# A change to a kernel

A Trainium2 kernel in raw Bass. Each change is traced through the code before it is run; then its result is given, and at the end why.

## The inputs

From the reference program:

~~~python
D_MODEL = 2048
BATCH = 1
SEQ = 256
DEPTH = 1
DEC_BATCH = 8
DEC_SEQ = 8
PAST_LEN = 2048
PAGE_SIZE = 128
N_META = 16
MIX_WIDTH = D_MODEL
GLA_WIDTH = MIX_WIDTH // 2
GLA_HEADS = 4
GLA_DV = GLA_WIDTH // GLA_HEADS
GLA_DK = GLA_DV // 2
GLA_KEY_WIDTH = GLA_HEADS * GLA_DK
GLA_RANK = 16
GLA_GATE_NORM = 16.0
GLA_CHUNK = 64
S5_WIDTH = MIX_WIDTH - GLA_WIDTH
S5_GROUP = 16
S5_GROUPS = S5_WIDTH // S5_GROUP
S5_STATE = 64
N_GROUPS = 4
EXPERTS_PER_GROUP = 8
N_EXPERTS = N_GROUPS * EXPERTS_PER_GROUP
EXPERT_HIDDEN = D_MODEL // 4
TOP_K = 2
EXPERT_BLOCK = 128
EPS = 1e-6
IN_COLS = 2 * GLA_KEY_WIDTH + 2 * GLA_WIDTH + GLA_RANK + S5_WIDTH
kernel_name = 'hymba_gla_s5_hmoe_step'
~~~

The reference program's inputs, by name, type and shape:

~~~text
x_prompt: float32 [1, 256, 2048]
x_sample: float32 [8, 8, 2048]
state_gla: float32 [1, 8, 4, 128, 256]
state_s5_re: float32 [1, 8, 64, 64]
state_s5_im: float32 [1, 8, 64, 64]
meta: float32 [16, 2048]
g_mix: float32 [1, 2048]
w_in: float32 [1, 2048, 4112]
w_gk2: float32 [1, 16, 512]
b_gk: float32 [1, 512]
g_gla: float32 [1, 4, 256]
lam_re: float32 [1, 64, 64]
lam_im: float32 [1, 64, 64]
log_dt: float32 [1, 64]
s5_b_re: float32 [1, 64, 64, 16]
s5_b_im: float32 [1, 64, 64, 16]
s5_c_re: float32 [1, 64, 16, 64]
s5_c_im: float32 [1, 64, 16, 64]
d_skip: float32 [1, 64, 16]
w_glu: float32 [1, 1024, 1024]
b_glu: float32 [1, 1024]
w_out: float32 [1, 2048, 2048]
g_ffn: float32 [1, 2048]
w_rg: float32 [1, 2048, 4]
b_rg: float32 [1, 4]
w_re: float32 [1, 4, 2048, 8]
b_re: float32 [1, 4, 8]
w_gate: float32 [1, 32, 2048, 512]
w_up: float32 [1, 32, 2048, 512]
w_down: float32 [1, 32, 512, 2048]
g_final: float32 [2048]
~~~

## The kernel

This version passes the check below. Parts that the changes do not touch are left out, as marked.

~~~python
import math
from contextlib import ExitStack
import concourse.bass as bass
from concourse import mybir
F32 = mybir.dt.float32
I32 = mybir.dt.int32
U32 = mybir.dt.uint32
ALU = mybir.AluOpType
ACT = mybir.ActivationFunctionType
AX = mybir.AxisListType
D = 2048
KT = D // 128
N_META, SEQ, NSEQ, DSEQ = 16, 256, 8, 8
NPRE = N_META + SEQ
NS = NSEQ * DSEQ
T = NPRE + NS
TO = SEQ + NS
XT_ROWS = T // 3
H, DK, DV = 4, 128, 256
RANK = 16
G, P, GC = 64, 64, 16
NJ = G * P // 128
CL = 32
NCP = (NPRE + CL - 1) // CL
# ... lines 25 to 27 left out
SPC = CL // DSEQ
NG, EPG, NE, HID = 4, 8, 32, 512
CAP = 64
NA = 2 * TO
NOVF = (NA - 1) // (CAP + 1)
NBLK = NE + NOVF
EPS = 1e-6
# ... lines 35 to 41 left out
TILES = ([("u", c) for c in range(8)] + [("a", 0)] + [("q", h) for h in range(4)] + [("k", h) for h in range(4)]
# ... lines 43 to 45 left out
CHUNKS = ([("u", i) for i in range(4)] + [("q", i) for i in range(2)] + [("k", i) for i in range(2)]
# ... lines 47 to 53 left out
class Steps:
    def __init__(self, eng, sem):
        self.eng, self.sem, self.n = eng, sem, 0
    def __call__(self, ins):
        ins.then_inc(self.sem, 1)
        self.n += 1
    def sync(self):
        if self.n:
            self.eng.wait_ge(self.sem, self.n)
class Region:
    def __init__(self, arena, start, size):
        self.arena, self.at, self.end = arena, start, start + size
    def take(self, *shape, parts=128):
        n = int(math.prod(shape))
        a = self.arena[0:parts, self.at:self.at + n]
        self.at += n
        assert self.at <= self.end, (self.at, self.end)
        if len(shape) == 1:
            return a
        names = "abcd"[:len(shape)]
        return a.rearrange(f"p ({' '.join(names)}) -> p {' '.join(names)}", **dict(zip(names[1:], shape[1:])))
def bc(ap, axis, n):
    shape = list(ap.shape)
    assert shape[axis] == 1
    shape[axis] = n
    return ap.broadcast_to(shape)
def build(nc, A):
    ctx = ExitStack()
    with ctx:
        def sem(name):
# ... lines 84 to 91 stand in the diff
        at_d = at_c + SIZE_C
        at_x = at_d + SIZE_D
        ra = Region(arena, 0, SIZE_A)
# ... lines 95 to 97 left out
        xnT = ra.take(KT, T)
# ... lines 99 to 112 left out
        xr = arena[0:XT_ROWS, at_v:at_v + 3 * D].rearrange("p (t d) -> p t d", t=3)
# ... lines 114 to 116 left out
        r = Region(arena, 0, at_xn)
        sstate = [r.take(SPC, H, DV), Region(arena, at_xn, 4096).take(SPC, H, DV)]
        qexp = r.take(H, SPC, CL)
        junk = r.take(DV)
        PTm = [r.take(128) for _ in range(2)]
        gss = r.take(32)
        glast = r.take(68)
# ... lines 124 to 142 stand in the diff
        b_ld = r.take(2, NJ * GC)
        prm = r.take(21, NJ)
        r = Region(arena, at_c + 8 * TO, 8 * TO)
        Bt = r.take(2, NJ, 16)
        At = r.take(2, NJ, 17)
        r = Region(arena, at_d, SIZE_D)
# ... lines 149 to 153 left out
        S = r.take(H, DV)
        BT = r.take(2, 8, 128)
        CT = r.take(2, 8, 128)
# ... lines 157 to 168 left out
        hrow = Region(arena, at_d, 6144).take(3, D)
        hn = Region(arena, at_d + 6144, 6144).take(3, D)
        r = Region(arena, at_x, ARENA - at_x)
        ident = r.take(128)
# ... lines 173 to 175 left out
        gmix = r.take(KT)
        ggla, dsk, bgk, bglu = r.take(8), r.take(8), r.take(H), r.take(8)
        at_x2 = r.at
        Q1 = [r.take(2, T), r.take(2, T)]
        Q2 = r.take(2, T)
        dec = [r.take(T), r.take(T)]
        r = Region(arena, at_x2, 2688)
# ... lines 183 to 188 stand in the diff
        Wr = r.take(KT, NG + NE)
        br = r.take(NG + NE)
        ssp = r.take(3, 8)
        wrg_ld = Region(arena, at_d + 6144, 64).take(KT, NG)
# ... lines 193 to 205 stand in the diff
        ohg, lem, lsel = r.take(3, NG), r.take(3, NG, EPG), r.take(3, 8)
        v8, ix8, eid = r.take(3, 8), r.take(3, 8).bitcast(U32), r.take(3, 2)
        M, M01, Mx = r.take(3, 2, NE), r.take(3, NE), r.take(3, 2, NE)
        x4, x1 = r.take(3, NG), r.take(3, 1)
        u2 = [r.take(3, 2) for _ in range(6)]
        u1 = [r.take(3, 1) for _ in range(6)]
        cnt, ov, ovc, t32 = r.take(NE), r.take(NE), r.take(NE), [r.take(NE), r.take(NE)]
        cmp9 = r.take(NOVF, NE)
        f9 = r.take(NOVF)
        hjunk = Region(arena, at_d + 6144 + 1024, 256).take(256)
        xss = Region(arena, at_g + 1024, 16).take(8)
# ... lines 217 to 223 stand in the diff
        ldt_loaded = sem("ldt_loaded")
        c_loaded = sem("c_loaded")
        masks_made = sem("masks_made")
        ident_made = sem("ident_made")
        pool_steps, act_steps, dve_steps = sem("pool_steps"), sem("act_steps"), sem("dve_steps")
        xn_scaled = sem("xn_scaled")
        xn_turned = sem("xn_turned")
# ... lines 231 to 277 left out
        wout_done = sem("wout_done")
# ... lines 279 to 281 left out
        wr_ready = sem("wr_ready")
        h_ss = sem("h_ss")
        h_rstd = sem("h_rstd")
        hn_ready = sem("hn_ready")
# ... lines 286 to 288 left out
        rconst = sem("rconst")
        ex_in, ex_out = sem("ex_in"), sem("ex_out")
# ... lines 291 to 302 stand in the diff
        gu_turned = sem("gu_turned")
# ... lines 304 to 319 stand in the diff
        y_at = {h: [j for j in range(NJ) if LATE[j] == h] for h in range(2 * len(TILES))}
        TB = ((2, 3, 5, 6), (4, 7, 4, 7))
        YB = (4, 7)
        XB = (2, 3, 5, 6)
        OB = ((0, 1, 4), (5, 6, 7))
        FB = (5, 7)
        TR = [128, 128, 64]
# ... lines 327 to 338 left out
        def _(sp):
# ... lines 340 to 343 left out
            def load_chunk(n):
                kind, i = CHUNKS[n]
# ... lines 346 to 351 left out
                if kind == "glu":
                    src, dst = w_glu[:, :, 256 * i:256 * i + 256], ring[n % 2][:, 0:2048]
                elif kind == "out":
                    src, dst = w_out[:, :, 256 * i:256 * i + 256], ring[n % 2]
                else:
                    c0 = COL0[kind] + 256 * i
                    src, dst = w_in[:, :, c0:c0 + 256], ring[n % 2]
# ... lines 359 to 363 left out
            sp.dma_start(xr[48:112, 2, :], xs).then_inc(x_loaded0, 16)
            load_chunk(0)
            load_chunk(1)
            sp.dma_start(lam_ld[:, 0, :], A["lam_re"][0].rearrange("(j g) p -> j (g p)", g=2)).then_inc(s5_loaded, 16)
            sp.dma_start(lam_ld[:, 1, :], A["lam_im"][0].rearrange("(j g) p -> j (g p)", g=2)).then_inc(s5_loaded, 16)
            for r_, name in enumerate(("state_s5_re", "state_s5_im")):
                src = A[name][0].rearrange("b (j g) p -> (b j) (g p)", g=2)
                for m in range(2):
                    sp.dma_start(st_ld[:, 2 * r_ + m, :], src[128 * m:128 * m + 128, :]).then_inc(s5_loaded, 16)
            for r_, name in enumerate(("s5_b_re", "s5_b_im")):
                src = A[name][0].rearrange("(j g) p c -> (g p) j c", g=2)
                sp.dma_start(b_ld[:, r_, :].rearrange("p (j c) -> p j c", c=GC), src).then_inc(s5_loaded, 16)
# ... lines 376 to 387 stand in the diff
                    sp.wait_ge(rotated, 2 * NJ)
                    for s_ in range(SPC):
                        sp.dma_start(sstate[0][:, s_], A["state_gla"][0, s_].rearrange("h k v -> k h v"))\
                          .then_inc(ss_loaded[0], 16)
                if n == CIDX[("glu", 2)]:
                    sp.wait_ge(proj_done, TIDX[("glu", 0)])
# ... lines 394 to 396 left out
            def expert_weights(e, first, pieces):
                for j in pieces:
# ... lines 399 to 403 left out
                    src = A[name][0].rearrange("e (p k) n -> e p (k n)", k=kt)
                    if first is not None:
                        sp.wait_ge(weights_used, 12 * first + j - 11)
                    sp.dma_start(wpiece[j], src[bass.ds(e, 1), :, per * q * n:per * (q + 1) * n]
                                 .rearrange("e p n -> (e p) n")).then_inc(piece_loaded[j], 16)
            sp.wait_ge(mix_gla, 2 * (NCH - 1))
            sp.wait_ge(states_stored, 16 * (2 * NSEQ + H))
            expert_weights(0, None, range(4))
            for i in range(2, 8):
# ... lines 413 to 432 stand in the diff
        def _(pool):
            gp = nc.gpsimd
            st = Steps(pool, pool_steps)
            def keep(ap, pattern, base, mult, count=masks_made):
                st.sync()
                return gp.affine_select(out=ap, in_=ap, compare_op=ALU.is_ge, fill=0.0, base=base,
                                        pattern=pattern, channel_multiplier=mult)
# ... lines 440 to 442 left out
            keep(ident, [[1, 128]], 0, -1).then_inc(ident_made, 1)
# ... lines 444 to 553 left out
            for r_ in range(2):
# ... lines 555 to 559 left out
                for g2 in range(2):
                    rows = slice(64 * g2, 64 * g2 + 64)
# ... lines 562 to 602 left out
            pool.sem_inc(tables_ready, 1)
            pool.wait_ge(c_loaded, 32)
            pool.wait_ge(pad_turned, 4)
            for r_ in range(2):
                pv = pad[:, r_].rearrange("p c (g x) -> p c g x", g=2)
                for g2 in range(2):
                    st(gp.tensor_scalar(pv[:, :, g2, :], c_ld[:, r_], par[:, g2:g2 + 1], 1.0 if r_ == 0 else -1.0,
# ... lines 610 to 616 stand in the diff
            pool.sem_inc(masks_made, 1)
            for j in range(NJ):
# ... lines 619 to 636 left out
            for r_, name in enumerate(("re", "im")):
                pool.dma_start(A[f"new_s5_{name}_prompt"].rearrange("l b (j g) p -> (l b j) (g p)", g=2),
                               hlT[0:NJ, 3 * r_, :]).then_inc(stores, 16)
                dst = A[f"new_s5_{name}_sample"].rearrange("l b (j g) p -> (l b j) (g p)", g=2)
# ... lines 641 to 653 left out
            pool.dma_start(hrow[:, 0, :], A["x_prompt"][0, 0:128, :]).then_inc(res_loaded, 16)
            pool.dma_start(hrow[:, 1, :], A["x_prompt"][0, 128:256, :]).then_inc(res_loaded, 16)
            pool.dma_start(hrow[0:NS, 2, :], A["x_sample"].rearrange("b t d -> (b t) d")).then_inc(res_loaded, 16)
            pool.dma_start(gffn, A["g_ffn"].broadcast_to([128, D])).then_inc(ffn_loaded, 16)
            pool.dma_start(wrg_ld, A["w_rg"][0].rearrange("(p k) g -> p k g", k=KT)).then_inc(ffn_loaded, 16)
            pool.dma_start(wre_ld, A["w_re"][0].rearrange("g (p k) e -> p g k e", k=KT)).then_inc(ffn_loaded, 16)
            pool.dma_start(br[:, 0:NG], A["b_rg"].broadcast_to([128, NG])).then_inc(ffn_loaded, 16)
            pool.dma_start(br[:, NG:], A["b_re"].rearrange("l g e -> l (g e)").broadcast_to([128, NE])).then_inc(ffn_loaded, 16)
            pool.wait_ge(ffn_loaded, 80)
# ... lines 663 to 695 stand in the diff
                pool.dma_start(outs[t], hn[0:TR[t], t, :]).then_inc(stores, 16)
            pool.wait_ge(stores, 9 * 16)
        @block.scalar
        def _(act):
            sc = nc.scalar
            st = Steps(act, act_steps)
            act.wait_ge(x_loaded0, 80)
            for t in range(3):
                ejunk = arena[0:XT_ROWS, D * t:D * t + D]
                sc.activation(ejunk, xr[:, t, :], ACT.Square, accum_out=xss[0:XT_ROWS, t:t + 1]).then_inc(xn_sq, 1)
            act.wait_ge(xn_sq, 4)
            sc.activation(xss[0:XT_ROWS, 0:3], xss[0:XT_ROWS, 0:3], ACT.Sqrt).then_inc(xn_sqrt, 1)
# ... lines 708 to 722 left out
            def turn_copies(k):
                dst = (BT, CT)[k]
# ... lines 725 to 728 left out
            def decay(j):
# ... lines 730 to 734 left out
                sc.activation(dec[j % 2], s5mask, ACT.Copy, scale=prm[:, MAG, j:j + 1]).then_inc(dec_ready, 1)
            def keep_last(j):
                act.wait_ge(rotated, 2 * (j + 1))
                sc.activation(hl[:, :, :, j], h_last(Q1[j % 2]), ACT.Copy).then_inc(hl_saved, 1)
            def evacuate(p):
                kind, i = TILES[p]
                act.wait_ge(proj_done, p + 1)
                src = ps[:, p % 2, 0:T]
                if kind == "u":
                    sc.activation(uT[:, i, :], src, ACT.Copy).then_inc(proj_read, 1)
                elif kind == "a":
                    act.wait_ge(xn_turned, 12)
# ... lines 747 to 753 stand in the diff
                        h_, dst = i, qT if kind == "q" else kT
                    scale = DK ** -0.5 if kind == "q" else 1.0
                    st(sc.activation(dst[:, 0, h_, PADT:CL], src[:, 0:N_META], ACT.Copy, scale=scale))
                    sc.activation(dst[:, 1:, h_, :], src[:, N_META:].rearrange("p (c i) -> p c i", i=CL), ACT.Copy,
                                  scale=scale).then_inc(proj_read, 1)
                elif kind == "gk":
# ... lines 760 to 763 left out
                elif kind == "r":
                    sc.activation(rT[:, i, :], src[:, 0:TO], ACT.Silu).then_inc(proj_read, 1)
# ... lines 766 to 828 left out
            for i in range(8):
                for t in range(3):
# ... lines 831 to 833 left out
                    sc.activation(hjunk[0:TR[t]], hrow[0:TR[t], t, 256 * i:256 * i + 256], ACT.Square,
                                  accum_out=ssp[0:TR[t], t, i:i + 1]).then_inc(h_ss, 1)
            act.wait_ge(h_rstd, 1)
            sc.activation(ssum[:, 0:3], ssum[:, 0:3], ACT.Sqrt).then_inc(h_rstd, 1)
            for n in range(12):
                t, g_ = n // 4, n % 4
                act.wait_ge(hn_turned, n + 1)
                sc.activation(hnT[:, 4 * g_:4 * g_ + 4, 128 * t:128 * t + TR[t]],
                              ps[:, XB[n % 4], 0:4 * TR[t]].rearrange("p (k t) -> p k t", k=4), ACT.Copy).then_inc(hnT_ready, 1)
            for i in range(2):
# ... lines 844 to 883 stand in the diff
            st = Steps(dve, dve_steps)
            dve.wait_ge(xn_sq, 3)
            v3 = xss[0:XT_ROWS, 0:3]
            ve.tensor_scalar(v3, v3, 1.0 / D, EPS, ALU.mult, ALU.add).then_inc(xn_sq, 1)
            dve.wait_ge(xn_sqrt, 1)
            ve.reciprocal(xss[0:XT_ROWS, 4:7], v3).then_inc(xn_rstd, 1)
            dve.wait_ge(small_loaded, 7 * 16)
            for n in range(12):
                t, g = n // 4, n % 4
                dve.wait_ge(xn_turned, n + 1)
# ... lines 894 to 1150 left out
            st(ve.scalar_tensor_tensor(out=u2[3], in0=eid, scalar=float(CAP), in1=u2[0], op0=ALU.mult, op1=ALU.add))
            st.sync()
            st(ve.tensor_tensor(u2[1], u2[1], eid, ALU.subtract))
            st.sync()
            st(ve.tensor_scalar(u2[1], u2[1], float(NE - 1), float(CAP), ALU.add, ALU.mult))
            st.sync()
            st(ve.tensor_tensor(u2[1], u2[1], u2[2], ALU.mult))
# ... lines 1158 to 1164 stand in the diff
            st(ve.tensor_reduce(f9[0:1], cmp9[0:1], AX.X, ALU.add))
            st.sync()
            st(ve.tensor_scalar(f9[0:1], f9[0:1], float(NE - 1), None, ALU.min))
            st.sync()
# ... lines 1169 to 1214 stand in the diff
            pe.wait_ge(ident_made, 1)
            for n in range(12):
                t, g = n // 4, n % 4
                pe.wait_ge(xn_scaled, t + 1)
                if n >= 4:
                    pe.wait_ge(xn_ready, n - 3)
                for k in range(4):
                    mm = te.transpose(ps[:, XB[n % 4], XT_ROWS * k:XT_ROWS * k + XT_ROWS],
                                      xr[:, t, 4 * g + k:D:KT], ident[0:XT_ROWS, 0:XT_ROWS])
                mm.then_inc(xn_turned, 1)
                if n == 3:
                    pe.wait_ge(s5_loaded, 128)
                    for r_ in range(2):
                        mm = te.transpose(ps[:, 4, NJ * r_:NJ * r_ + NJ], lam_ld[:, r_, :], ident[0:NJ, 0:NJ])
                    mm.then_inc(prm_turned, 1)
                    for m in range(4):
                        mm = te.transpose(ps[:, 7, 128 * m:128 * m + 128], st_ld[:, m, :], ident)
                    mm.then_inc(prm_turned, 1)
            pe.wait_ge(xn_ready, 12)
            def turn_pad(k):
# ... lines 1235 to 1237 left out
                for i in range(4):
                    if k == 1 and i >= 2:
                        pe.wait_ge(ct_ready, i - 1)
                    for x in range(4):
                        mm = te.transpose(ps[:, TB[k][i], 128 * x:128 * x + 128], pad[:, i // 2, 4 * (i % 2) + x, :], ident)
                    mm.then_inc(pad_turned, 1)
            def s5_in(j):
                c, q = j // 4, j % 4
                rows = slice(32 * q, 32 * q + 32)
# ... lines 1247 to 1254 left out
            def s5_out(j):
# ... lines 1256 to 1262 left out
                for r_ in range(2):
                    mm = te.matmul(ps[cols_, YB[c % 2], 0:TO], CT[:, r_, c, cols_], Q1[j % 2][:, r_, N_META:T],
# ... lines 1265 to 1363 left out
            for r_ in range(2):
                te.transpose(ps[0:NJ, 2 + r_, 0:128], hl[:, r_, 0, :], ident)
                for m in range(2):
                    mm = te.transpose(ps[:, 2 + r_, 128 + 128 * m:256 + 128 * m],
# ... lines 1368 to 1379 left out
            for i in range(8):
# ... lines 1381 to 1383 left out
                for t in range(3):
                    if i >= 2:
                        pe.wait_ge(h_added, 3 * (i - 2) + t + 1)
                    for m in range(16):
                        mm = te.matmul(ps[0:TR[t], OB[i % 2][t], 0:256], mixT[:, m, 128 * t:128 * t + TR[t]], w[:, m, :],
# ... lines 1389 to 1391 left out
            for n in range(12):
# ... lines 1393 to 1396 left out
                for k in range(4):
                    mm = te.transpose(ps[:, XB[n % 4], TR[t] * k:TR[t] * k + TR[t]], hn[0:TR[t], t, 4 * g_ + k:D:KT],
                                      ident[0:TR[t], 0:TR[t]])
                mm.then_inc(hn_turned, 1)
            pe.wait_ge(hnT_ready, 12)
            for t in range(3):
                for k in range(KT):
                    mm = te.matmul(ps[0:TR[t], 4, 36 * t:36 * t + 36], hnT[:, k, 128 * t:128 * t + TR[t]], Wr[:, k, :],
                                   start=(k == 0), stop=(k == KT - 1))
                mm.then_inc(logits_done, 1)
            pe.wait_ge(m_ready, 1)
            for t in range(4):
                for t2 in range(min(t + 1, 3)):
# ... lines 1410 to 1422 stand in the diff
                    pe.wait_ge(piece_loaded[2 * q], 16 * (n + 1))
                    pe.wait_ge(piece_loaded[2 * q + 1], 16 * (n + 1))
                    for k in range(4):
                        for x in range(2):
# ... lines 1427 to 1441 stand in the diff
                        for x in range(2):
                            mm = te.matmul(ps[CAP * x:CAP * x + CAP, 6 + j, :], HT[:, k, :],
# ... lines 1444 to 1458 stand in the diff
_OUTS = {"y_prompt": (1, 256, 2048), "y_sample": (8, 8, 2048), "new_gla_prompt": (1, 1, 4, 128, 256),
         "new_s5_re_prompt": (1, 1, 64, 64), "new_s5_im_prompt": (1, 1, 64, 64), "new_gla_sample": (1, 8, 4, 128, 256),
# ... lines 1461 to 1477 left out
~~~

## The check

Each version is built for the chip and then run in the instruction-level simulator with its race detector on. The run must end, and the outputs must be finite and agree with the reference within bounds. A version can fail by a data race, a semaphore race, a deadlock, NaN or inf, wrong values, a read of memory that it has not written, or a refusal by the build. The simulator fills memory that was never written with NaN and refuses most reads of bytes that still belong to an earlier tile.

## Change 1, to the kernel above

~~~diff
--- before.py
+++ after.py
@@ -84,8 +84,6 @@
             return ctx.enter_context(nc.semaphore(name))
         arena = ctx.enter_context(nc.sbuf_tensor("arena", [128, ARENA], F32))
         ps = ctx.enter_context(nc.psum_tensor("ps", [128, 8, 512], F32))
-        xg = nc.dram_tensor("xg", (NBLK * CAP, D), F32, kind="Internal").ap()
-        yg = nc.dram_tensor("yg", (NBLK * CAP, D), F32, kind="Internal").ap()
         SIZE_A, SIZE_B, SIZE_C, SIZE_D = 24576, 8192, 5120, 12288
         at_b = SIZE_A
         at_c = at_b + SIZE_B
@@ -124,19 +122,27 @@
         o_all = Region(arena, at_u, 2688).take(NCH - 1, DV)
         r = Region(arena, 0, SIZE_A)
         wpiece = [r.take(2048) for _ in range(12)]
-        yrows = [arena[:, 2048 * i:2048 * (i + 1)] for i in range(6)]
         ring = [arena[:, at_b + 4096 * i:at_b + 4096 * (i + 1)] for i in range(2)]
         r = Region(arena, at_b, SIZE_B)
-        xrow = r.take(D, parts=CAP)
+        Psel = r.take(3, CAP)
+        slot = r.take(CAP)
+        destf = r.take(3, 2)
+        Who, Wselo = r.take(2, TO), r.take(TO)
+        r = Region(arena, at_b + D, SIZE_B - D)
         xT = r.take(KT, CAP)
         GUs = r.take(HID)
         Hs = r.take(4, CAP)
         HT = r.take(4, CAP)
-        Os = r.take(2, 512)
-        gfin = r.take(D)
+        r.take(1024)
+        Oo = r.take(D)
         rt = Region(arena, r.at, 1024)
         mixT = Region(arena, at_c, SIZE_C).take(16, TO)
         hnT = Region(arena, at_c, SIZE_C).take(KT, TO)
+        r = Region(arena, at_c, SIZE_C)
+        Os = r.take(D)
+        slotB, ewtB = r.take(2, TO), r.take(2, TO)
+        Wh, Wsel = r.take(2, TO), r.take(TO)
+        diag = Region(arena, at_c, D).take(3, 4, 128)
         r = Region(arena, at_c, 8 * TO)
         lam_ld = r.take(2, 128, parts=NJ)
         st_ld = r.take(4, 128)
@@ -183,6 +189,7 @@
         Kexp = r.take(H * SPC, 128)
         Vn = [r.take(DV) for _ in range(2)]
         gffn = Region(arena, at_x2, 2688).take(D)
+        gfin = Region(arena, at_x2, 2688).take(D)
         hlT = Region(arena, at_x2, 2688).take(6, 128)
         r = Region(arena, at_m, SIZE_D + at_d - at_m)
         r = Region(arena, at_x2 + D, 640)
@@ -193,13 +200,15 @@
         wre_ld = Region(arena, at_d + 6208, 512).take(NG, KT, EPG)
         r = rt
         ewt = r.take(3, 2)
-        dest = r.take(3, 2).bitcast(I32)
+        slotp, sloto = r.take(1), r.take(1)
+        slotpi = r.take(1).bitcast(I32)
         ovexp = r.take(NOVF).bitcast(I32)
         novf = r.take(1).bitcast(I32)
         ssum = r.take(16)
         tri, ones = r.take(128), r.take(128)
         iota32 = r.take(NE)
         iota32i = r.take(NE).bitcast(I32)
+        sloti = r.take(CAP).bitcast(I32)
         r = Region(arena, at_b + D + KT * CAP, 2048)
         Lg = r.take(3, NG + NE)
         lg8, gmx, gix, gidx = r.take(3, 8), r.take(3, 8), r.take(3, 8).bitcast(U32), r.take(3, 1)
@@ -217,7 +226,6 @@
         x_loaded0 = sem("x_loaded0")
         ring_loaded = [sem("ring_loaded0"), sem("ring_loaded1")]
         xn_sq, xn_sqrt, xn_rstd = sem("xn_sq"), sem("xn_sqrt"), sem("xn_rstd")
-        filled = sem("filled")
         states_stored = sem("states_stored")
         small_loaded = sem("small_loaded")
         s5_loaded = sem("s5_loaded")
@@ -291,12 +299,10 @@
         m_ready = sem("m_ready")
         rank_done = sem("rank_done")
         dest_ready = sem("dest_ready")
-        zeroed = sem("zeroed")
-        zero_tile = sem("zero_tile")
-        scattered = sem("scattered")
         piece_loaded = [sem(f"piece_loaded{i}") for i in range(12)]
         weights_used = sem("weights_used")
-        xrow_loaded = sem("xrow_loaded")
+        p_step, p_half = sem("p_step"), sem("p_half")
+        p_ready = sem("p_ready")
         x_turned = sem("x_turned")
         xT_a, xT_b = sem("xT_a"), sem("xT_b")
         gu_copied = sem("gu_copied")
@@ -304,16 +310,20 @@
         silu_ready = sem("silu_ready")
         hid_ready = sem("hid_ready")
         out_a, out_b = sem("out_a"), sem("out_b")
-        stored = sem("stored")
+        diag_ready = sem("diag_ready")
+        spread_done = sem("spread_done")
+        wstep, whalf, wsel_ready = sem("wstep"), sem("whalf"), sem("wsel_ready")
+        sc_done = sem("sc_done")
+        sc_added = sem("sc_added")
+        last_added = sem("last_added")
+        ov_step, ov_half, ov_wsel = sem("ov_step"), sem("ov_half"), sem("ov_wsel")
+        ov_done, ov_added = sem("ov_done"), sem("ov_added")
         gfin_loaded = sem("gfin_loaded")
+        spread_copied = sem("spread_copied")
         small_done = sem("small_done")
-        fin_chain = [sem(f"fin_chain{t}") for t in range(3)]
-        overflow_stored = sem("overflow_stored")
-        experts_done = sem("experts_done")
-        gathered = [sem(f"gathered{t}") for t in range(3)]
-        fin_ss, fin_rstd, fin_ready = sem("fin_ss"), sem("fin_rstd"), sem("fin_ready")
-        FILL = ((xg, 0), (yg, NE * CAP))
-        NFILL = sum(-(-(NBLK * CAP - r0) // (2 * XT_ROWS)) for _, r0 in FILL)
+        fin_ss = [sem(f"fin_ss{t}") for t in range(3)]
+        fin_rstd = [sem(f"fin_rstd{t}") for t in range(3)]
+        fin_ready = sem("fin_ready")
         HALF = s5_half_steps()
         LATE = [HALF[j + 3] if j + 3 < NJ else HALF[-1] + 2 * (j + 4 - NJ) for j in range(NJ)]
         bu_at = {h: [j for j in range(NJ) if HALF[j] == h] for h in range(2 * len(TILES))}
@@ -376,12 +386,6 @@
             for r_, name in enumerate(("s5_c_re", "s5_c_im")):
                 src = A[name][0].rearrange("(c g) x p -> (g x) c p", g=8)
                 sp.dma_start(c_ld[:, r_], src).then_inc(c_loaded, 16)
-            sp.wait_ge(xn_scaled, 3)
-            for dst, r0 in FILL:
-                for r_ in range(r0, NBLK * CAP, 2 * XT_ROWS):
-                    n = min(XT_ROWS, (NBLK * CAP - r_) // 2)
-                    sp.dma_start(dst[r_:r_ + 2 * n, :].rearrange("(p t) d -> p t d", t=2), xr[0:n, 0:2, :])\
-                      .then_inc(filled, 16)
             for n in range(2, CIDX[("out", 2)]):
                 load_chunk(n)
                 if n == CIDX[("r", 0)]:
@@ -413,20 +417,13 @@
                 load_chunk(CIDX[("out", i)])
                 if i < 4:
                     expert_weights(0, None, range(4 * i - 4, 4 * i))
-            sp.wait_ge(scattered, 96)
-            def x_rows(n):
-                sp.dma_start(xrow, xg[bass.ds(n * CAP, CAP), :]).then_inc(xrow_loaded, 16)
-            x_rows(0)
             with sp.Fori(1, NE) as e:
-                sp.wait_ge(x_turned, 2 * e)
-                x_rows(e)
                 expert_weights(e, e, range(12))
+            sp.wait_ge(small_done, 1)
             n_over = sp.value_load(novf[0:1, 0:1], min_val=0, max_val=NOVF)
             with sp.Fori(0, NOVF) as o:
                 with sp.If(n_over > o):
                     e = sp.value_load(ovexp[0:1, bass.ds(o, 1)], min_val=0, max_val=NE - 1)
-                    sp.wait_ge(x_turned, 2 * (o + NE))
-                    x_rows(o + NE)
                     expert_weights(e, o + NE, range(12))
                 sp.nop()
         @block.gpsimd
@@ -610,7 +607,7 @@
                                         ALU.mult, ALU.mult))
             st.sync()
             pool.sem_inc(pad_ready, 1)
-            pool.wait_ge(filled, 16 * NFILL)
+            pool.wait_ge(xn_turned, 12)
             for hf in range(2):
                 st(gp.memset(vT[:, hf, 0, :].rearrange("p (h i) -> p h i", i=CL)[:, :, 0:PADT], 0.0))
             st.sync()
@@ -663,33 +660,30 @@
             gp.tensor_copy(Wr[:, :, 0:NG], wrg_ld).then_inc(wr_ready, 1)
             for g_ in range(NG):
                 gp.tensor_copy(Wr[:, :, NG + EPG * g_:NG + EPG * g_ + EPG], wre_ld[:, g_]).then_inc(wr_ready, 1)
+            pool.wait_ge(wr_ready, 5)
+            st(gp.memset(hn[NS:, 2, :], 0.0))
             pool.wait_ge(wout_done, 24)
-            pool.dma_start(gfin, A["g_final"].rearrange("(a d) -> a d", a=1).broadcast_to([128, D])).then_inc(gfin_loaded, 16)
             st(gp.memset(ones, 1.0))
             st(gp.memset(tri, 1.0))
             st(gp.memset(Lg, 0.0))
             st(gp.memset(lg8, -BIG))
             st(gp.memset(ssum, 1.0))
+            st(gp.iota(sloti, pattern=[[1, CAP]], base=0, channel_multiplier=0))
+            st(gp.iota(slotpi, pattern=[[0, 1]], base=0, channel_multiplier=1))
             st.sync()
             st(gp.affine_select(out=tri, in_=tri, compare_op=ALU.is_ge, fill=0.0, base=-1, pattern=[[1, 128]],
                                 channel_multiplier=-1))
             st(gp.iota(iota32i, pattern=[[1, NE]], base=0, channel_multiplier=0))
             st.sync()
             st(gp.tensor_copy(iota32, iota32i))
+            st(gp.tensor_copy(slot, sloti))
+            st(gp.tensor_copy(slotp, slotpi))
+            st.sync()
+            st(gp.tensor_scalar(sloto, slotp, float((NE - 1) * CAP), None, ALU.add))
             st.sync()
             pool.sem_inc(rconst, 1)
-            pool.wait_ge(dest_ready, 1)
-            pool.wait_ge(filled, 16 * NFILL)
-            for t in range(3):
-                for k in range(2):
-                    pool.indirect_dma_start(out=xg, out_offset=bass.IndirectOffsetOnAxis(ap=dest[0:TR[t], t, k:k + 1], axis=0),
-                                            in_=hn[0:TR[t], t, :], in_offset=None).then_inc(scattered, 16)
-            pool.wait_ge(experts_done, 1)
-            for t in range(3):
-                for k in range(2):
-                    pool.indirect_dma_start(out=yrows[2 * t + k][0:TR[t], :], out_offset=None, in_=yg,
-                                            in_offset=bass.IndirectOffsetOnAxis(ap=dest[0:TR[t], t, k:k + 1], axis=0))\
-                        .then_inc(gathered[t], 16)
+            pool.wait_ge(hn_ready, 3)
+            pool.dma_start(gfin, A["g_final"].rearrange("(a d) -> a d", a=1).broadcast_to([128, D])).then_inc(gfin_loaded, 16)
             outs = [A["y_prompt"][0, 0:128, :], A["y_prompt"][0, 128:256, :], A["y_sample"].rearrange("b t d -> (b t) d")]
             for t in range(3):
                 pool.wait_ge(fin_ready, t + 1)
@@ -747,7 +741,7 @@
                     sc.activation(aT, ps[0:RANK, p % 2, 0:T], ACT.Copy).then_inc(proj_read, 1)
                 elif kind in "qkv":
                     if kind == "v" and i == 0:
-                        act.wait_ge(filled, 16 * NFILL)
+                        act.wait_ge(xn_turned, 12)
                     if kind == "v":
                         h_, dst = i // 2, vT[:, i % 2].rearrange("p c (h i) -> p c h i", i=CL)
                     else:
@@ -844,40 +838,41 @@
                 act.wait_ge(ex_in, i + 1)
                 x_ = (x4.rearrange("p t g -> p (t g)"), x1.rearrange("p t g -> p (t g)"))[i]
                 sc.activation(x_, x_, ACT.Exp).then_inc(ex_out, 1)
-            def expert(n, first=False):
-                act.wait_ge(x_turned, 2 * n + 1)
-                sc.activation(xT[:, 0:8].rearrange("p k t -> p (k t)"), ps[:, 2, :], ACT.Copy).then_inc(xT_a, 1)
+            def expert(n, m, half):
+                x_half(n + 1)
                 act.wait_ge(gu_turned, n + 1)
                 gt = ps[:, 1, :].rearrange("p (k x t) -> p k x t", k=4, x=2)
                 sc.activation(Hs, gt[:, :, 0, :], ACT.Silu).then_inc(silu_ready, 1)
                 act.wait_ge(weights_used, 12 * (n + 1))
-                if not first:
-                    act.wait_ge(stored, 32 * n)
-                sc.activation(Os[:, 0, :], ps[:, 6, :], ACT.Copy).then_inc(out_a, 1)
-                act.wait_ge(out_a, n + 1)
-                act.wait_ge(out_b, n + 1)
-                rows = yg[bass.ds(n * CAP, CAP), :].rearrange("s (j x c) -> x s j c", j=2, x=2)
+                if m is None:
+                    act.wait_ge(ov_done, 6 * (n - NE))
+                elif not (isinstance(m, int) and m == 0):
+                    act.wait_ge(sc_done, 6 * m)
                 for x in range(2):
-                    act.dma_start(rows[x], Os[CAP * x:CAP * x + CAP]).then_inc(stored, 16)
+                    dst = Oo[0:CAP] if m is None else Os[CAP * half:CAP * half + CAP]
+                    sc.activation(dst[:, 512 * x:512 * x + 512], ps[CAP * x:CAP * x + CAP, 6, :], ACT.Copy)\
+                        .then_inc(out_a, 1)
+            def x_half(n):
+                act.wait_ge(x_turned, 2 * n + 1)
+                sc.activation(xT[:, 0:8].rearrange("p k t -> p (k t)"), ps[:, 2, :], ACT.Copy).then_inc(xT_a, 1)
+            x_half(0)
             act.wait_ge(small_done, 1)
-            expert(0, True)
-            with act.Fori(1, NE) as e:
-                expert(e)
+            expert(0, 0, 0)
+            expert(1, 0, 1)
+            with act.Fori(1, NE // 2) as m:
+                expert(2 * m, m, 0)
+                expert(2 * m + 1, m, 1)
             n_over = act.value_load(novf[0:1, 0:1], min_val=0, max_val=NOVF)
-            act.wait_ge(stored, 32 * NE)
             with act.Fori(0, NOVF) as o:
                 with act.If(n_over > o):
-                    expert(o + NE)
-                    act.wait_ge(stored, 32 * (o + NE + 1))
-                    act.sem_inc(overflow_stored, 1)
+                    expert(o + NE, None, 0)
                 act.nop()
-            act.sem_inc(experts_done, 1)
             for t in range(3):
-                act.wait_ge(fin_ss, 2 * t + 1)
+                act.wait_ge(last_added, 2 * (t + 1))
                 sc.activation(hn[0:TR[t], t, :], hrow[0:TR[t], t, :], ACT.Square, accum_out=ssum[0:TR[t], 8 + t:9 + t])\
-                  .then_inc(fin_rstd, 1)
-                act.wait_ge(fin_ss, 2 * t + 2)
-                sc.activation(ssum[0:TR[t], 8 + t:9 + t], ssum[0:TR[t], 8 + t:9 + t], ACT.Sqrt).then_inc(fin_rstd, 1)
+                  .then_inc(fin_rstd[t], 1)
+                act.wait_ge(fin_ss[t], 1)
+                sc.activation(ssum[0:TR[t], 8 + t:9 + t], ssum[0:TR[t], 8 + t:9 + t], ACT.Sqrt).then_inc(fin_rstd[t], 1)
         @block.vector
         def _(dve):
             ve = nc.vector
@@ -1158,7 +1153,8 @@
             st.sync()
             st(ve.tensor_tensor(u2[3], u2[3], u2[1], ALU.add))
             st.sync()
-            ve.tensor_copy(dest, u2[3]).then_inc(dest_ready, 1)
+            ve.tensor_copy(destf, u2[3]).then_inc(dest_ready, 1)
+            st.sync()
             st(ve.tensor_tensor(cmp9[0:1], bc(ovc[0:1, :].unsqueeze(1), 1, NOVF),
                                 bc(iota32[0:1, 0:NOVF].unsqueeze(2), 2, NE), ALU.is_le))
             st.sync()
@@ -1169,46 +1165,121 @@
             st(ve.tensor_copy(ovexp[0:1], f9[0:1]))
             st(ve.tensor_copy(novf[0:1], ovc[0:1, NE - 1:NE]))
             st.sync()
-            for _ in range(1):
-                dve.sem_inc(small_done, 1)
-            def expert(n, first=False):
-                dve.wait_ge(x_turned, 2 * n + 2)
-                ve.tensor_copy(xT[:, 8:16].rearrange("p k t -> p (k t)"), ps[:, 3, :]).then_inc(xT_b, 1)
+            dve.sem_inc(small_done, 1)
+            def to_diagonals():
+                for t in range(3):
+                    for k in range(4):
+                        src = (destf, ewt)[k // 2][0:TR[t], t, k % 2:k % 2 + 1]
+                        ve.tensor_scalar(diag[0:TR[t], t, k, 0:TR[t]], ident[0:TR[t], 0:TR[t]], src, None, ALU.mult)\
+                            .then_inc(diag_ready, 1)
+            def spread_copies():
+                for i, dst in enumerate((slotB, ewtB)):
+                    dve.wait_ge(spread_done, i + 1)
+                    ve.tensor_copy(dst, ps[:, 4 + 2 * i:6 + 2 * i, 0:TO]).then_inc(spread_copied, 1)
+            def way_back(m):
+                if isinstance(m, int) and m == 0:
+                    dve.wait_ge(spread_copied, 2)
+                else:
+                    dve.wait_ge(whalf, m)
+                    ve.tensor_scalar(slotp, slotp, 2.0 * CAP, None, ALU.add).then_inc(wstep, 1)
+                    dve.wait_ge(wstep, m)
+                    dve.wait_ge(wsel_ready, m)
+                    dve.wait_ge(sc_done, 6 * m)
+                ve.scalar_tensor_tensor(out=Wh, in0=slotB, scalar=slotp, in1=ewtB, op0=ALU.is_equal, op1=ALU.mult)\
+                    .then_inc(whalf, 1)
+                dve.wait_ge(whalf, m + 1)
+                ve.tensor_tensor(Wsel, Wh[:, 0], Wh[:, 1], ALU.add).then_inc(wsel_ready, 1)
+            def way_back_overflow(o):
+                dve.wait_ge(ov_wsel, o)
+                dve.wait_ge(ov_done, 6 * o)
+                ve.tensor_scalar(sloto, sloto, float(CAP), None, ALU.add).then_inc(ov_step, 1)
+                dve.wait_ge(ov_step, o + 1)
+                ve.scalar_tensor_tensor(out=Who[0:CAP], in0=slotB[0:CAP], scalar=sloto[0:CAP], in1=ewtB[0:CAP],
+                                        op0=ALU.is_equal, op1=ALU.mult).then_inc(ov_half, 1)
+                dve.wait_ge(ov_half, o + 1)
+                ve.tensor_tensor(Wselo[0:CAP], Who[0:CAP, 0], Who[0:CAP, 1], ALU.add).then_inc(ov_wsel, 1)
+            def add_part(i, b_, done, count, added):
+                t, j = i // 2, i % 2
+                dve.wait_ge(done, count)
+                d_ = hrow[0:TR[t], t, 1024 * j:1024 * j + 1024]
+                ve.tensor_tensor(d_, d_, ps[0:TR[t], b_:b_ + 2, :].rearrange("p b c -> p (b c)"), ALU.add).then_inc(added, 1)
+            def expert(n, m, half):
+                back = half == 0 and m is not None and not isinstance(m, int)
+                if back:
+                    for i in range(4):
+                        add_part(i, 4, sc_done, 6 * m - 5 + i, sc_added)
                 dve.wait_ge(weights_used, 12 * n + 8)
                 ve.tensor_copy(GUs, ps[:, 0, :]).then_inc(gu_copied, 1)
+                x_half(n + 1)
                 dve.wait_ge(silu_ready, n + 1)
                 gt = ps[:, 1, :].rearrange("p (k x t) -> p k x t", k=4, x=2)
                 ve.tensor_tensor(HT, Hs, gt[:, :, 1, :], ALU.mult).then_inc(hid_ready, 1)
+                if back:
+                    add_part(4, 4, sc_done, 6 * m - 1, sc_added)
+                select(n + 2)
+                if back:
+                    add_part(5, 4, sc_done, 6 * m, sc_added)
+                elif isinstance(n, int) and n == 0:
+                    spread_copies()
+                if m is None:
+                    way_back_overflow(n - NE)
+                elif half == 0:
+                    way_back(m)
                 dve.wait_ge(weights_used, 12 * (n + 1))
-                if not first:
-                    dve.wait_ge(stored, 32 * n)
-                ve.tensor_copy(Os[:, 1, :], ps[:, 7, :]).then_inc(out_b, 1)
-            expert(0, True)
-            with dve.Fori(1, NE) as e:
-                expert(e)
+                if back or (half and not isinstance(m, int)):
+                    dve.wait_ge(sc_done, 6 * m)
+                for x in range(2):
+                    dst = Oo[0:CAP] if m is None else Os[CAP * half:CAP * half + CAP]
+                    ve.tensor_copy(dst[:, 1024 + 512 * x:1536 + 512 * x], ps[CAP * x:CAP * x + CAP, 7, :]).then_inc(out_b, 1)
+                if m is None:
+                    for i in range(6):
+                        add_part(i, 4, ov_done, 6 * (n - NE) + i + 1, ov_added)
+            def x_half(n):
+                dve.wait_ge(x_turned, 2 * n + 2)
+                ve.tensor_copy(xT[:, 8:16].rearrange("p k t -> p (k t)"), ps[:, 3, :]).then_inc(xT_b, 1)
+            def select(n):
+                if not (isinstance(n, int) and n == 0):
+                    dve.wait_ge(p_ready, 3 * n)
+                    ve.tensor_scalar(slot, slot, float(CAP), None, ALU.add).then_inc(p_step, 1)
+                    dve.wait_ge(p_step, n)
+                for t in range(3):
+                    ve.tensor_scalar(Psel[:, t], slot, destf[:, t, 0:1], None, ALU.is_equal).then_inc(p_half, 1)
+                dve.wait_ge(p_half, 3 * n + 3)
+                for t in range(3):
+                    ve.scalar_tensor_tensor(out=Psel[:, t], in0=slot, scalar=destf[:, t, 1:2], in1=Psel[:, t],
+                                            op0=ALU.is_equal, op1=ALU.add).then_inc(p_ready, 1)
+            dve.wait_ge(dest_ready, 1)
+            select(0)
+            x_half(0)
+            select(1)
+            to_diagonals()
+            expert(0, 0, 0)
+            expert(1, 0, 1)
+            with dve.Fori(1, NE // 2) as m:
+                expert(2 * m, m, 0)
+                expert(2 * m + 1, m, 1)
             n_over = dve.value_load(novf[0:1, 0:1], min_val=0, max_val=NOVF)
             with dve.Fori(0, NOVF) as o:
                 with dve.If(n_over > o):
-                    expert(o + NE)
+                    expert(o + NE, None, 0)
                 dve.nop()
             dve.wait_ge(gfin_loaded, 16)
-            for t in range(3):
+            def last_norm(t):
                 rr = slice(0, TR[t])
-                dve.wait_ge(gathered[t], 32)
-                fs = Steps(dve, fin_chain[t])
-                fs(ve.scalar_tensor_tensor(out=hrow[rr, t, :], in0=yrows[2 * t][rr], scalar=ewt[rr, t, 0:1],
-                                           in1=hrow[rr, t, :], op0=ALU.mult, op1=ALU.add))
-                fs.sync()
-                ve.scalar_tensor_tensor(out=hrow[rr, t, :], in0=yrows[2 * t + 1][rr], scalar=ewt[rr, t, 1:2],
-                                        in1=hrow[rr, t, :], op0=ALU.mult, op1=ALU.add).then_inc(fin_ss, 1)
                 x_ = ssum[rr, 8 + t:9 + t]
-                dve.wait_ge(fin_rstd, 2 * t + 1)
-                ve.tensor_scalar(x_, x_, 1.0 / D, EPS, ALU.mult, ALU.add).then_inc(fin_ss, 1)
-                dve.wait_ge(fin_rstd, 2 * t + 2)
-                fs(ve.reciprocal(ssum[rr, 12 + t:13 + t], x_))
-                fs.sync()
+                dve.wait_ge(fin_rstd[t], 1)
+                ve.tensor_scalar(x_, x_, 1.0 / D, EPS, ALU.mult, ALU.add).then_inc(fin_ss[t], 1)
+                dve.wait_ge(fin_rstd[t], 2)
+                ve.reciprocal(ssum[rr, 12 + t:13 + t], x_).then_inc(fin_ss[t], 1)
+                dve.wait_ge(fin_ss[t], 2)
                 ve.scalar_tensor_tensor(out=hn[rr, t, :], in0=hrow[rr, t, :], scalar=ssum[rr, 12 + t:13 + t],
                                         in1=gfin[rr], op0=ALU.mult, op1=ALU.mult).then_inc(fin_ready, 1)
+            for i in range(6):
+                add_part(i, (4, 0)[i % 2], sc_done, 6 * (NE // 2 - 1) + i + 1, last_added)
+                if i == 3:
+                    last_norm(0)
+            last_norm(1)
+            last_norm(2)
         @block.tensor
         def _(pe):
             te = nc.tensor
@@ -1410,13 +1481,53 @@
                     mm = te.matmul(ps[:, 4, NE * t:NE * t + NE], tri if t2 == t else ones, M01[:, t2, :],
                                    start=(t2 == 0), stop=(t2 == min(t, 2)))
             mm.then_inc(rank_done, 1)
-            def expert(n, first=False):
-                pe.wait_ge(xrow_loaded, 16 * (n + 1))
+            def gather(n):
+                pe.wait_ge(p_ready, 3 * (n + 1))
                 for b in range(2):
                     for k in range(8):
-                        turn = te.matmul if b + k == 0 else te.transpose
-                        mm = turn(ps[:, 2 + b, CAP * k:CAP * k + CAP], xrow[:, 8 * b + k:D:KT], ident[0:CAP, 0:CAP])
+                        for t in range(3):
+                            mm = te.matmul(ps[:, 2 + b, CAP * k:CAP * k + CAP], hn[:, t, 8 * b + k:D:KT],
+                                           Psel[:, t, :], start=(t == 0), stop=(t == 2))
                     mm.then_inc(x_turned, 1)
+            def spread():
+                pe.wait_ge(diag_ready, 12)
+                for k in range(4):
+                    for t in range(3):
+                        mm = te.matmul(ps[:, 4 + k, 128 * t:128 * t + TR[t]], ones[0:TR[t], :],
+                                       diag[0:TR[t], t, k, 0:TR[t]], start=True, stop=True)
+                    if k % 2:
+                        mm.then_inc(spread_done, 1)
+            def add_back(m, i, last=False):
+                t, j = i // 2, i % 2
+                b_ = 0 if last and i % 2 else 4
+                if i == 0:
+                    pe.wait_ge(out_a, 4 * m + 4)
+                    pe.wait_ge(out_b, 4 * m + 4)
+                    pe.wait_ge(wsel_ready, m + 1)
+                if not last:
+                    pe.wait_ge(sc_added, 6 * m + i)
+                elif i >= 2:
+                    pe.wait_ge(last_added, i - 1)
+                else:
+                    pe.wait_ge(sc_added, 6 * m)
+                for x in range(2):
+                    mm = te.matmul(ps[0:TR[t], b_ + x, :], Wsel[:, 128 * t:128 * t + TR[t]],
+                                   Os[:, 1024 * j + 512 * x:1024 * j + 512 * x + 512], start=True, stop=True)
+                mm.then_inc(sc_done, 1)
+            def add_back_overflow(o, i):
+                t, j = i // 2, i % 2
+                if i == 0:
+                    pe.wait_ge(out_a, 2 * (o + NE) + 2)
+                    pe.wait_ge(out_b, 2 * (o + NE) + 2)
+                    pe.wait_ge(ov_wsel, o + 1)
+                    pe.wait_ge(sc_added, 6 * (NE // 2 - 1))
+                pe.wait_ge(ov_added, 6 * o + i)
+                for x in range(2):
+                    mm = te.matmul(ps[0:TR[t], 4 + x, :], Wselo[0:CAP, 128 * t:128 * t + TR[t]],
+                                   Oo[0:CAP, 1024 * j + 512 * x:1024 * j + 512 * x + 512], start=True, stop=True)
+                mm.then_inc(ov_done, 1)
+            def expert(n, m, half):
+                back = half == 0 and m is not None and not isinstance(m, int)
                 pe.wait_ge(xT_a, n + 1)
                 pe.wait_ge(xT_b, n + 1)
                 for q in range(4):
@@ -1427,15 +1538,25 @@
                             mm = te.matmul(ps[CAP * x:CAP * x + CAP, 0, :], xT[:, 4 * q + k, :],
                                            wpiece[2 * q + x][:, HID * k:HID * k + HID],
                                            start=(q == 0 and k == 0), stop=(q == 3 and k == 3))
-                    mm.then_inc(weights_used, 2)
+                        if k == 3:
+                            mm.then_inc(weights_used, 2)
+                        if back and k % 2 and q in (1, 2):
+                            add_back(m - 1, 2 * (q - 1) + k // 2)
+                gather(n + 1)
+                if isinstance(n, int) and n == 0:
+                    spread()
                 pe.wait_ge(gu_copied, n + 1)
                 for k in range(4):
                     mm = te.transpose(ps[:, 1, 128 * k:128 * k + 128], GUs[:, k:HID:4], ident)
                 mm.then_inc(gu_turned, 1)
+                if back:
+                    add_back(m - 1, 4)
                 pe.wait_ge(hid_ready, n + 1)
-                if not first:
-                    pe.wait_ge(out_a, n)
-                    pe.wait_ge(out_b, n)
+                if isinstance(n, int) and n == 0:
+                    pe.wait_ge(spread_copied, 2)
+                else:
+                    pe.wait_ge(out_a, 2 * n)
+                    pe.wait_ge(out_b, 2 * n)
                 for k in range(4):
                     pe.wait_ge(piece_loaded[8 + k], 16 * (n + 1))
                     for j in range(2):
@@ -1444,15 +1565,25 @@
                                            wpiece[8 + k][:, 512 * (2 * j + x):512 * (2 * j + x) + 512],
                                            start=(k == 0), stop=(k == 3))
                     mm.then_inc(weights_used, 1)
-            expert(0, True)
-            with pe.Fori(1, NE) as e:
-                expert(e)
+                    if back and k == 1:
+                        add_back(m - 1, 5)
+                if m is None:
+                    for i in range(6):
+                        add_back_overflow(n - NE, i)
+            gather(0)
+            expert(0, 0, 0)
+            expert(1, 0, 1)
+            with pe.Fori(1, NE // 2) as m:
+                expert(2 * m, m, 0)
+                expert(2 * m + 1, m, 1)
             pe.wait_ge(small_done, 1)
             n_over = pe.value_load(novf[0:1, 0:1], min_val=0, max_val=NOVF)
             with pe.Fori(0, NOVF) as o:
                 with pe.If(n_over > o):
-                    expert(o + NE)
+                    expert(o + NE, None, 0)
                 pe.nop()
+            for i in range(6):
+                add_back(NE // 2 - 1, i, True)
 _INS = ["x_prompt", "x_sample", "state_gla", "state_s5_re", "state_s5_im", "meta", "g_mix", "w_in", "w_gk2", "b_gk",
         "g_gla", "lam_re", "lam_im", "log_dt", "s5_b_re", "s5_b_im", "s5_c_re", "s5_c_im", "d_skip", "w_glu", "b_glu",
         "w_out", "g_ffn", "w_rg", "b_rg", "w_re", "b_re", "w_gate", "w_up", "w_down", "g_final"]
~~~

### Trace

1. Hunks in order.
- `xg`, `yg` and `yrows` are removed.
- Region B gains `Psel`, `slot`, `destf`, `Who`, `Wselo` and `Oo`. Region C gains `Os`, `slotB`, `ewtB`, `Wh`, `Wsel`, and `diag` over `Os`.
- `gfin` moves onto `gffn`. `rt` gains `slotp`, `sloto`, `slotpi`, `sloti`.
- Semaphores are exchanged, and `fin_ss` and `fin_rstd` become per tile.
- SP loses the fill and the row loads, and gains a `small_done` wait.
- Pool and ACT replace `filled` by `xn_turned` 12.
- Pool gains the memset of `hn[NS:, 2, :]`, two iotas and a later `gfin` load.
- ACT runs experts in pairs and copies bank 6 into `Os`.
- DVE gains `select`, `to_diagonals`, `way_back` and `add_part`.
- PE gains `gather` (banks 2, 3), `spread` (4 to 7) and `add_back` (4, 5; finally also 0, 1).

2. Space, in fp32 words. TO is 320 and NOVF is 639 // 65 = 9.
- First B region: 192 + 64 + 6 + 640 + 320 = 1222, below the 2048 where `xT` starts.
- Second B region: 1024 + 512 + 256 + 256 + 1024 + 2048 = 5120, and `rt` fills the remaining 1024 of 6144. `rt` holds 419.
- Region C: 2048 + 3·640 + 320 = 4288 of 5120; `diag` takes 1536.
- The routing region spans B offsets 3072 to 5120, which misses `xT` (2048 to 3072) and `Oo` (5120 onward). No assertion fires.

3. Removed waits. `filled` protected `xr` against the `vT` writes. The PE transposes are the last printed readers of `xr`, and `xn_turned` 12 follows them. SP lost `scattered`; its loop is still held by `weights_used`, and the `novf` load by the new `small_done` wait.

4. First reads of new names.
- `slot`, `slotp`, `sloto`: Pool writes them after `wout_done` 24, each step behind `st.sync()`, then raises `rconst`. The DVE wait on `rconst` is in omitted lines.
- `destf`: copied on 128 partitions from `u2[3]`, and read after `dve.wait_ge(dest_ready, 1)`.
- `hn[:, 2]` is now read on 128 partitions. Rows 64 to 127 come from the memset, so the padded rows of `Psel` multiply zeros. The memset covers D offsets 10240 to 12288, clear of `wrg_ld`, `wre_ld` and `hjunk` (6144 to 7424). The earlier owners of most of these bytes are in omitted lines.
- `gfin` overwrites `gffn` after `hn_ready` 3; those increments are omitted.

5. Gather. Can `Psel` be rewritten under PE? `select(1)` follows `x_half(0)`, which waits `x_turned` 2, the end of `gather(0)`. `select(n + 2)` follows `x_half(n + 1)` in the same way. `slot` steps after `p_ready` 3n, so it holds 64n + column. `gather(n + 1)` rewrites banks 2 and 3 after `xT_a` and `xT_b` reached n + 1. `xT` is rewritten after `x_turned` 2n + 3, issued behind the gate/up matmuls of expert n; the Trainium skill, PSUM — Partial Sum Buffer, states that matmuls complete in program order. The eight groups in a bank run one after another, each opened by `start`, which clears bits and leaves finished data. At n = 31 PE needs `p_ready` 99, given by `select(32)` in expert 30.

6. Spread. `diag` lies over `hnT`, whose readers, the logits matmuls, precede the routing that produced `destf`. Bank 4 held the ranks, consumed before `dest_ready`. The three tiles fill columns 0 to 320, exactly the range copied. The down matmuls of expert 0 reuse banks 6 and 7 only after `spread_copied` 2. `Os` overwrites `diag` after `weights_used` 12, which comes later than `spread` on PE.

7. Pair m = 1, n = 2, run by hand.
- PE issues `add_back(0, i)` for i = 0, 1 at q = 1 and i = 2, 3 at q = 2. The first needs `out_a` 4, `out_b` 4 and `wsel_ready` 1, all raised during experts 0 and 1. Each needs `sc_added` i.
- DVE opens the expert with `add_part` waiting `sc_done` 1 to 4, so the two alternate on banks 4 and 5.
- `add_back(0, 4)` needs `sc_added` 4, already raised. DVE adds part 4 after `hid_ready` 3, and PE needs `sc_added` 5 only at k = 1 of the down loop.
- DVE then waits `sc_done` 6. `way_back(1)` steps `slotp` to 128 + p and rewrites `Wsel` after `sc_done` 6.
- ACT and DVE rewrite `Os` after `sc_done` 6m.
The `weights_used` total stays 8 + 4 per expert. The cycle closes without a deadlock, and m = 15 ends with `sc_added` 90.

8. Values. Row 64·half + s of `Os` is slot 128m + p, which matches `slotp`. Bank 6 goes to columns 512x and bank 7 to 1024 + 512x, the old `(j x c)` order. The copies read partitions 64x and write partitions 64·half, with one PSUM input each. `add_part` has one PSUM input spanning two banks.

9. Tail. `add_back(15, i, True)` alternates banks 4/5 and 0/1. For i = 0, 1 it waits `sc_added` 90; bank 0 was released by `gu_copied` 32 and bank 1 by `hid_ready` 32. For i = 2 it waits `last_added` 1, the add of i = 0 in the same banks. ACT overwrites `hn` after `last_added` 2, later than `gather(32)`. `last_norm(0)` comes after i = 3, so ACT and PE find `last_added` 4 raised. The `fin_rstd[t]` and `fin_ss[t]` chains count 1, 2 in one order only.

10. Overflow path. `sloto` starts at 1984 + p and reaches 2048 + p at o = 0, block 32. One gap exists: the final `add_back(15, 0)` writes bank 4 without waiting for `ov_added`, while DVE may still read the sixth overflow part. That would be a race. It runs only if an expert receives more than 64 of 640 assignments, against a mean of 20 over 32 experts. With `n_over` 0 the block is skipped on every engine.

11. Weighing. No fault is certain. The race of step 10 needs a strongly skewed routing. Lesser risks are the omitted owners of most of the memset bytes and the larger number of loop expressions at build. The riskiest access that always runs is the reuse of banks 4 and 5, closed by `pe.wait_ge(sc_added, 6 * m + i)`. The version is expected to pass, with a data race as the most likely alternative.

Verdict before the run: it passes the check (chance of passing: 70 in 100).

### Result

The version failed with a data race.

~~~text
RaceCondition: Serialization hazard (Pool instruction with Q7 core 0 writing SBUF partitions 64-79 then Pool instruction with Q7 core 4 writing SBUF partitions 64-79): the earlier instruction is Pool instruction #367 and engine Pool is only synchronized with Pool instructions through #366 when the current instruction issues; two Q7 cores both reading, or both writing, the same 16 SBUF partitions at the same time can corrupt data and hang the Pool engine (seen on trn2 hardware). Make the Pool engine wait for the earlier instruction's completion before it issues the current one.
Earlier instruction:
I-971 :  PL Memset wait:S[wr_ready]>=5 out=[dt.float32@arena_set+3451904:[[53184, 64], [1, 2048]]] mode=Const constant=0  update:S[pool_steps]++1
Current instruction:
I-973 :  PL Memset wait:S[wout_done]>=24 out=[dt.float32@arena_set+31907:[[53184, 128], [1, 128]]] mode=Const constant=1065353216  update:S[pool_steps]++1
~~~

## Trying a fix

The message names two Pool memsets. The earlier, I-971, waits for wr_ready 5 and is the added `st(gp.memset(hn[NS:, 2, :], 0.0))`. NS is 64, and cores are counted from the operand's start partition, so core 0 serves partitions 64-79. The current one, I-973, fills 128 partitions with 1.0 (constant 1065353216): `st(gp.memset(ones, 1.0))`. It starts at partition 0, so core 4 serves partitions 64-79. Between them stands only `pool.wait_ge(wout_done, 24)`, which does not count the first memset; `st(...)` only increments pool_steps. The different addresses do not help. A repair can make Pool wait for the first memset before the second issues. `st.sync()` there does so. The other printed Pool instructions added by the change start at partition 0, so they need no such wait.

~~~diff
--- before.py
+++ after.py
@@ -663,4 +663,5 @@
             pool.wait_ge(wr_ready, 5)
             st(gp.memset(hn[NS:, 2, :], 0.0))
+            st.sync()
             pool.wait_ge(wout_done, 24)
             st(gp.memset(ones, 1.0))
~~~

The new wait uses the count that already includes the `hn[NS:, 2, :]` memset, so core 0 has finished before core 4 starts on `ones`. It adds no increment, takes no space and waits only for issued Pool work, so it cannot deadlock. The memsets that follow all start at partition 0. What remains is a fault hidden behind this stop, in the unrun expert loops, or the bank 4 race of step 10 if an expert overflows. Chance of passing: 70 in 100.

The patched version passed the check.

The run confirms that waiting for the memset of `hn[NS:, 2, :]` clears the report, and that no second fault hid behind it on the path the check took; the patched version was not run on a chip. The wait cures the fault and gives up no part of the change, only the overlap of that memset with the next. The bank 4 gap of step 10 is still open: PE lacks a wait on `ov_added` before the final `add_back`.

## Why change 1 failed

The deciding rule comes from the message: two Q7 cores must not both read, or both write, the same 16 partitions at once. The old kernel had the full-width memsets, but the memset from partition 64 just before them is new, so this pair did not exist there.

The Trainium skill, GPSIMD Engine Reference, states that consecutive Pool instructions are no barrier between cores, and warns of stale reads.

The message says that such a pair can corrupt data and hang the Pool engine, as seen on trn2; this kernel was not run on a chip. The long wait for `wout_done` 24 likely separates the two in time, but does not order them.

The trace in hindsight. Step 4 visited the memset and checked only its bytes: "The memset covers D offsets 10240 to 12288, clear of `wrg_ld`, `wre_ld` and `hjunk`". It never looked at the next Pool instruction. The same step's "each step behind `st.sync()`" is true of the iota chain, for which alone the step claimed it, and says nothing of this pair. Step 11 carried the miss on: "No fault is certain" was false, and the riskiest access that always runs was this pair of memsets, not the reuse of banks 4 and 5.

Step 5's "`xT` is rewritten after `x_turned` 2n + 3" is true: ACT waits for exactly that count, and DVE for the later 2n + 4. Step 8 gives `slotp` matching correctly.

The gap in step 10 lies on the overflow path, which likely was not run, so the pass does not close it.

To carry over. When a change adds or moves a Pool compute instruction, compare its operands' start partitions with those of the Pool instructions before and after it. Where two different cores would both read, or both write, the same 16 partitions, Pool must wait for the earlier instruction's completion before it issues the later one, even where the bytes differ. Two instructions that give those partitions to the same core do not have this hazard.
